# Attention phase: reordered sink and softmax work for the sliding-window group, plus filler matmuls on the tensor engine

A Trainium2 kernel in raw Bass, reviewed for correctness before it was run.

## The reference

~~~python
import math
import jax, jax.numpy as jnp
from jax import lax
import numpy as np
D_MODEL = 1024
BATCH = 1
SEQ = 1024
DEPTH = 1
DEC_BATCH = 8
DEC_SEQ = 16
PAST_LEN = 256
CHUNK = 64
QBLOCK = 128
HEAD_DIM = 64
N_HEADS = D_MODEL // HEAD_DIM
GROUP_HEADS = N_HEADS // 4
SB_HEADS = GROUP_HEADS
SWA_HEADS = GROUP_HEADS
SWA_KV_HEADS = max(1, SWA_HEADS // 2)
SWA_GROUP = SWA_HEADS // SWA_KV_HEADS
WINDOW = 128
DIFF_HEADS = GROUP_HEADS
DIFF_QK_DIM = HEAD_DIM // 2
FOX_HEADS = GROUP_HEADS
D_FF = 4 * D_MODEL
PLE_DIM = 256
NUM_BUCKETS = 32
MAX_DISTANCE = 128
T5_HEADS = SWA_HEADS + DIFF_HEADS
RMS_EPS = 1e-6
NEG_INF = -1e30
IN_WIDTHS = ((SB_HEADS * HEAD_DIM,) * 3
             + (SWA_HEADS * HEAD_DIM, SWA_KV_HEADS * HEAD_DIM, SWA_KV_HEADS * HEAD_DIM)
             + (DIFF_HEADS * HEAD_DIM,) * 3
             + (FOX_HEADS * HEAD_DIM,) * 3
             + (FOX_HEADS,))
D_IN = sum(IN_WIDTHS)
kernel_name = "hybrid_streaming_encoder_step"
def _rmsnorm(x, g):
    xf = x.astype(jnp.float32)
    y = xf * lax.rsqrt(jnp.mean(xf * xf, axis=-1, keepdims=True) + RMS_EPS)
    return (y * g.astype(jnp.float32)).astype(x.dtype)
def _t5_bucket(rel):
    nb = NUM_BUCKETS // 2
    max_exact = nb // 2
    ret = jnp.where(rel > 0, nb, 0)
    n = jnp.abs(rel)
    nf = jnp.maximum(n, 1).astype(jnp.float32)
    large = max_exact + (jnp.log(nf / max_exact) / math.log(MAX_DISTANCE / max_exact)
                         * (nb - max_exact)).astype(jnp.int32)
    large = jnp.minimum(large, nb - 1)
    return ret + jnp.where(n < max_exact, n, large)
def _t5_bias(table, q_pos, k_pos, h0, h1):
    bucket = _t5_bucket(k_pos[None, :] - q_pos[:, None])
    return jnp.moveaxis(table[:, h0:h1].astype(jnp.float32)[bucket], -1, 0)
def _sweep_queries(fn, q_pos, *q_arrays):
    sq = q_pos.shape[0]
    if sq <= QBLOCK or sq % QBLOCK:
        return fn(q_pos, *q_arrays)
    nb = sq // QBLOCK
    def to_blocks(a):
        return jnp.swapaxes(a.reshape(a.shape[0], nb, QBLOCK, *a.shape[2:]), 0, 1)
    xs = (q_pos.reshape(nb, QBLOCK),) + tuple(to_blocks(a) for a in q_arrays)
    out = lax.map(lambda args: fn(*args), xs)
    out = jnp.swapaxes(out, 0, 1)
    return out.reshape(out.shape[0], sq, *out.shape[3:])
def _stick_breaking(q, k, v, q_pos, k_pos):
    scale = HEAD_DIM ** -0.5
    kf, vf = k.astype(jnp.float32), v.astype(jnp.float32)
    def block(qp, qb):
        z = jnp.einsum('bqhd,bkhd->bhqk', qb.astype(jnp.float32), kf) * scale
        mask = k_pos[None, :] < qp[:, None]
        log_keep = jnp.where(mask, -jax.nn.softplus(z), 0.0)
        after = lax.cumsum(log_keep, axis=3, reverse=True) - log_keep
        w = jnp.where(mask, jnp.exp(jax.nn.log_sigmoid(z) + after), 0.0)
        return jnp.einsum('bhqk,bkhd->bqhd', w, vf).astype(v.dtype)
    return _sweep_queries(block, q_pos, q)
def _diff_attention(q, k, v, q_pos, k_pos, lam, table):
    scale = DIFF_QK_DIM ** -0.5
    kf, vf = k.astype(jnp.float32), v.astype(jnp.float32)
    def block(qp, qb):
        s = jnp.einsum('bqhmd,bkhmd->bmhqk', qb.astype(jnp.float32), kf) * scale
        s = s + _t5_bias(table, qp, k_pos, SWA_HEADS, T5_HEADS)
        mask = (k_pos[None, :] // CHUNK) <= (qp[:, None] // CHUNK)
        p = jax.nn.softmax(jnp.where(mask, s, NEG_INF), axis=-1)
        w = p[:, 0] - lam * p[:, 1]
        return jnp.einsum('bhqk,bkhd->bqhd', w, vf).astype(v.dtype)
    return _sweep_queries(block, q_pos, q)
def _forgetting_attention(q, k, v, q_pos, k_pos, f_q, f_k):
    scale = HEAD_DIM ** -0.5
    kf, vf = k.astype(jnp.float32), v.astype(jnp.float32)
    fk = jnp.swapaxes(f_k, 1, 2)[:, :, None, :]
    def block(qp, qb, fq):
        s = jnp.einsum('bqhd,bkhd->bhqk', qb.astype(jnp.float32), kf) * scale
        s = s + jnp.swapaxes(fq, 1, 2)[..., None] - fk
        mask = k_pos[None, :] <= qp[:, None]
        p = jax.nn.softmax(jnp.where(mask, s, NEG_INF), axis=-1)
        return jnp.einsum('bhqk,bkhd->bqhd', p, vf).astype(v.dtype)
    return _sweep_queries(block, q_pos, q, f_q)
def _swa_core(q, k, v, sinks, bias, mask):
    scale = HEAD_DIM ** -0.5
    s = jnp.einsum('...qngd,...snd->...ngqs', q.astype(jnp.float32), k.astype(jnp.float32)) * scale + bias
    s = jnp.where(mask, s, NEG_INF)
    sink = jnp.broadcast_to(sinks.astype(jnp.float32).reshape(SWA_KV_HEADS, SWA_GROUP, 1, 1),
                            s.shape[:-1] + (1,))
    p = jax.nn.softmax(jnp.concatenate([s, sink], axis=-1), axis=-1)[..., :-1]
    return jnp.einsum('...ngqs,...snd->...qngd', p, v.astype(jnp.float32)).astype(v.dtype)
def _swa_prompt(q, k, v, sinks, table):
    b, s = q.shape[:2]
    nc = s // CHUNK
    npad = WINDOW // CHUNK
    band = CHUNK * (npad + 1)
    qc = q.reshape(b, nc, CHUNK, SWA_KV_HEADS, SWA_GROUP, HEAD_DIM)
    def to_band(a):
        ap = jnp.pad(a, ((0, 0), (WINDOW, 0), (0, 0), (0, 0)))
        ac = ap.reshape(b, nc + npad, CHUNK, SWA_KV_HEADS, HEAD_DIM)
        return jnp.concatenate([ac[:, j:j + nc] for j in range(npad + 1)], axis=2)
    kb, vb = to_band(k), to_band(v)
    q_loc = jnp.arange(CHUNK)
    k_loc = jnp.arange(band) - WINDOW
    bias = _t5_bias(table, q_loc, k_loc, 0, SWA_HEADS).reshape(SWA_KV_HEADS, SWA_GROUP, CHUNK, band)
    k_abs = jnp.arange(nc)[:, None] * CHUNK - WINDOW + jnp.arange(band)[None, :]
    mask = (k_abs >= 0)[:, None, None, None, :]
    out = _swa_core(qc, kb, vb, sinks, bias, mask)
    return out.reshape(b, s, SWA_HEADS * HEAD_DIM)
def _swa_sample(q, k, v, q_pos, k_pos, sinks, table):
    b, s = q.shape[:2]
    q_chunk = q_pos[:, None] // CHUNK
    mask = ((k_pos[None, :] // CHUNK) <= q_chunk) & (k_pos[None, :] >= q_chunk * CHUNK - WINDOW)
    bias = _t5_bias(table, q_pos, k_pos, 0, SWA_HEADS).reshape(SWA_KV_HEADS, SWA_GROUP, s, -1)
    qg = q.reshape(b, s, SWA_KV_HEADS, SWA_GROUP, HEAD_DIM)
    return _swa_core(qg, k, v, sinks, bias, mask).reshape(b, s, SWA_HEADS * HEAD_DIM)
def _project(xn, w_in, b_f):
    b, s, _ = xn.shape
    parts = jnp.split(xn @ w_in, np.cumsum(IN_WIDTHS)[:-1].tolist(), axis=-1)
    aq, ak, av, bq, bk, bv, cq, ck, cv, dq, dk, dv, df = parts
    hd = lambda t, h: t.reshape(b, s, h, HEAD_DIM)
    dif = lambda t: t.reshape(b, s, DIFF_HEADS, 2, DIFF_QK_DIM)
    logf = jax.nn.log_sigmoid(df.astype(jnp.float32) + b_f.astype(jnp.float32))
    return (hd(aq, SB_HEADS), hd(ak, SB_HEADS), hd(av, SB_HEADS),
            bq, hd(bk, SWA_KV_HEADS), hd(bv, SWA_KV_HEADS),
            dif(cq), dif(ck), hd(cv, DIFF_HEADS),
            hd(dq, FOX_HEADS), hd(dk, FOX_HEADS), hd(dv, FOX_HEADS), logf)
def _layer(h, p_l, past, lam_init, g_attn, w_in, b_f, sinks, lam_q, lam_k, diff_gain, rel_bias,
           w_out, g_mlp, w_up, w_down, w_ple_gate, w_ple_proj):
    b, s, _ = h.shape
    xn = _rmsnorm(h, g_attn)
    aq, ak, av, bq, bk, bv, cq, ck, cv, dq, dk, dv, dlogf = _project(xn, w_in, b_f)
    new_b = jnp.stack([bk, bv], axis=2)
    if past is None:
        q_pos = jnp.arange(s)
        k_pos = q_pos
        a_k, a_v, c_k, c_v, d_k, d_v, lf_all = ak, av, ck, cv, dk, dv, dlogf
        b_out = _swa_prompt(bq, bk, bv, sinks, rel_bias)
        b_state = new_b[:, -min(WINDOW, s):]
    else:
        a_past, b_past, c_past, d_past, lf_past = past
        plen = a_past.shape[1]
        wk = b_past.shape[1]
        q_pos = plen + jnp.arange(s)
        k_pos = jnp.arange(plen + s)
        a_k = jnp.concatenate([a_past[:, :, 0], ak], axis=1)
        a_v = jnp.concatenate([a_past[:, :, 1], av], axis=1)
        c_k = jnp.concatenate([c_past[:, :, 0].reshape(b, plen, DIFF_HEADS, 2, DIFF_QK_DIM), ck], axis=1)
        c_v = jnp.concatenate([c_past[:, :, 1], cv], axis=1)
        d_k = jnp.concatenate([d_past[:, :, 0], dk], axis=1)
        d_v = jnp.concatenate([d_past[:, :, 1], dv], axis=1)
        lf_all = jnp.concatenate([lf_past.astype(jnp.float32), dlogf], axis=1)
        b_buf = jnp.concatenate([b_past, new_b], axis=1)
        b_kpos = jnp.arange(plen - wk, plen + s)
        b_out = _swa_sample(bq, b_buf[:, :, 0], b_buf[:, :, 1], q_pos, b_kpos, sinks, rel_bias)
        b_state = b_buf[:, -wk:]
    a_out = _stick_breaking(aq, a_k, a_v, q_pos, k_pos)
    lq, lk = lam_q.astype(jnp.float32), lam_k.astype(jnp.float32)
    lam = jnp.exp(jnp.sum(lq[0] * lk[0])) - jnp.exp(jnp.sum(lq[1] * lk[1])) + lam_init
    c_out = _diff_attention(cq, c_k, c_v, q_pos, k_pos, lam, rel_bias)
    c_out = _rmsnorm(c_out, diff_gain) * (1.0 - lam_init)
    f_cum = jnp.cumsum(lf_all, axis=1)
    d_out = _forgetting_attention(dq, d_k, d_v, q_pos, k_pos, f_cum[:, -s:], f_cum)
    o = jnp.concatenate([a_out.reshape(b, s, -1), b_out, c_out.reshape(b, s, -1),
                         d_out.reshape(b, s, -1)], axis=-1)
    h = h + o @ w_out
    hn = _rmsnorm(h, g_mlp)
    h = h + jnp.square(jax.nn.relu(hn @ w_up)) @ w_down
    h = h + jax.nn.sigmoid(h @ w_ple_gate) * (p_l @ w_ple_proj)
    state = (jnp.stack([ak, av], axis=2),
             b_state,
             jnp.stack([ck.reshape(b, s, DIFF_HEADS, HEAD_DIM), cv], axis=2),
             jnp.stack([dk, dv], axis=2),
             dlogf.astype(h.dtype))
    return h, state
def setup_inputs(seed: int = 0) -> dict:
    key = jax.random.key(seed)
    ks = jax.random.split(key, 26)
    nrm = lambda k, shape, sc: jax.random.normal(k, shape, jnp.float32) * sc
    wk = min(WINDOW, PAST_LEN)
    return {
        "x_prompt": nrm(ks[0], (BATCH, SEQ, D_MODEL), 1.0),
        "x_sample": nrm(ks[1], (DEC_BATCH, DEC_SEQ, D_MODEL), 1.0),
        "cache_a_kv": nrm(ks[2], (DEPTH, DEC_BATCH, PAST_LEN, 2, SB_HEADS, HEAD_DIM), 1.0),
        "cache_b_kv": nrm(ks[3], (DEPTH, DEC_BATCH, wk, 2, SWA_KV_HEADS, HEAD_DIM), 1.0),
        "cache_c_kv": nrm(ks[4], (DEPTH, DEC_BATCH, PAST_LEN, 2, DIFF_HEADS, HEAD_DIM), 1.0),
        "cache_d_kv": nrm(ks[5], (DEPTH, DEC_BATCH, PAST_LEN, 2, FOX_HEADS, HEAD_DIM), 1.0),
        "cache_d_logf": jax.nn.log_sigmoid(2.0 + nrm(ks[6], (DEPTH, DEC_BATCH, PAST_LEN, FOX_HEADS), 0.5)),
        "p_prompt": nrm(ks[7], (DEPTH, BATCH, SEQ, PLE_DIM), 1.0),
        "p_sample": nrm(ks[8], (DEPTH, DEC_BATCH, DEC_SEQ, PLE_DIM), 1.0),
        "g_attn": 1.0 + nrm(ks[9], (DEPTH, D_MODEL), 0.05),
        "w_in": nrm(ks[10], (DEPTH, D_MODEL, D_IN), D_MODEL ** -0.5),
        "b_f": 2.0 + nrm(ks[11], (DEPTH, FOX_HEADS), 0.1),
        "swa_sinks": nrm(ks[12], (DEPTH, SWA_HEADS), 0.5),
        "lam_q": nrm(ks[13], (DEPTH, 2, DIFF_QK_DIM), 0.1),
        "lam_k": nrm(ks[14], (DEPTH, 2, DIFF_QK_DIM), 0.1),
        "diff_gain": 1.0 + nrm(ks[15], (DEPTH, HEAD_DIM), 0.05),
        "rel_bias": nrm(ks[16], (NUM_BUCKETS, T5_HEADS), 0.1),
        "w_out": nrm(ks[17], (DEPTH, D_MODEL, D_MODEL), D_MODEL ** -0.5),
        "g_mlp": 1.0 + nrm(ks[18], (DEPTH, D_MODEL), 0.05),
        "w_up": nrm(ks[19], (DEPTH, D_MODEL, D_FF), D_MODEL ** -0.5),
        "w_down": nrm(ks[20], (DEPTH, D_FF, D_MODEL), D_FF ** -0.5),
        "w_ple_gate": nrm(ks[21], (DEPTH, D_MODEL, D_MODEL), D_MODEL ** -0.5),
        "w_ple_proj": nrm(ks[22], (DEPTH, PLE_DIM, D_MODEL), PLE_DIM ** -0.5),
        "g_final": 1.0 + nrm(ks[23], (D_MODEL,), 0.05),
    }
def reference(x_prompt, x_sample, cache_a_kv, cache_b_kv, cache_c_kv, cache_d_kv, cache_d_logf,
              p_prompt, p_sample, g_attn, w_in, b_f, swa_sinks, lam_q, lam_k, diff_gain, rel_bias,
              w_out, g_mlp, w_up, w_down, w_ple_gate, w_ple_proj, g_final):
    hp, hs = x_prompt, x_sample
    sp_all, ss_all = [], []
    for i in range(DEPTH):
        lam_init = 0.8 - 0.6 * math.exp(-0.3 * i)
        lw = (g_attn[i], w_in[i], b_f[i], swa_sinks[i], lam_q[i], lam_k[i], diff_gain[i], rel_bias,
              w_out[i], g_mlp[i], w_up[i], w_down[i], w_ple_gate[i], w_ple_proj[i])
        hp, sp = _layer(hp, p_prompt[i], None, lam_init, *lw)
        past = (cache_a_kv[i], cache_b_kv[i], cache_c_kv[i], cache_d_kv[i], cache_d_logf[i])
        hs, ss = _layer(hs, p_sample[i], past, lam_init, *lw)
        sp_all.append(sp)
        ss_all.append(ss)
    y_prompt = _rmsnorm(hp, g_final)
    y_sample = _rmsnorm(hs, g_final)
    a_kv_prompt = jnp.stack([t[0] for t in sp_all])
    a_kv_sample = jnp.stack([t[0] for t in ss_all])
    b_kv_prompt = jnp.stack([t[1] for t in sp_all])
    b_kv_sample = jnp.stack([t[1] for t in ss_all])
    c_kv_prompt = jnp.stack([t[2] for t in sp_all])
    c_kv_sample = jnp.stack([t[2] for t in ss_all])
    d_kv_prompt = jnp.stack([t[3] for t in sp_all])
    d_kv_sample = jnp.stack([t[3] for t in ss_all])
    d_logf_prompt = jnp.stack([t[4] for t in sp_all])
    d_logf_sample = jnp.stack([t[4] for t in ss_all])
    return (y_prompt, y_sample, a_kv_prompt, a_kv_sample, b_kv_prompt, b_kv_sample,
            c_kv_prompt, c_kv_sample, d_kv_prompt, d_kv_sample, d_logf_prompt, d_logf_sample)
_drawn_inputs = setup_inputs
def setup_inputs(seed=0):
    import zlib
    import numpy as np
    out = dict(_drawn_inputs(seed))
    spreads = {}
    factors = {'cache_d_logf': 6.569, 'swa_sinks': 8.0, 'lam_q': 3.683, 'lam_k': 6.49, 'diff_gain': 3.221}
    for name, (base, spread) in spreads.items():
        noise = np.random.default_rng([zlib.crc32(name.encode()), seed]).standard_normal(out[name].shape)
        drawn = base * np.exp(spread * noise) if base else spread * noise
        out[name] = __import__('jax').numpy.asarray(drawn.astype(out[name].dtype))
    for name, factor in factors.items():
        out[name] = (out[name] * factor).astype(out[name].dtype)
    return out
~~~

## The kernel before

This version passed the check below.

Parts that the change does not touch are left out, as marked.

~~~python
from contextlib import ExitStack
import concourse.bass as bass
from concourse import mybir
F32 = mybir.dt.float32
F32R = mybir.dt.float32r
ALU = mybir.AluOpType
ACT = mybir.ActivationFunctionType
AX = mybir.AxisListType
P = 128
D = 1024
SEQ = 1024
DEC_B, DEC_S, PAST = 8, 16, 256
TILES = (SEQ + DEC_B * DEC_S) // P
SAMPLE = TILES - 1
KD = D // P
HD = 64
D_IN = 2820
CHUNKS = 6
GT = 3 * P
NG = TILES // 3
CR = 2
D_FF = 4096
FB = 512
NFB = D_FF // FB
PLE = 256
KP = PLE // P
EPS = 1e-6
NEG = -1e30
LAM_INIT = 0.2
BAND = 384
RAW = 4
SLOTS = 8
C_ID, C_QB, C_SA, C_CA, C_CM, C_BM = 0, 128, 256, 384, 512, 768
C_QH, C_TSA, C_TCA, C_DG, C_BK, C_BK4, C_END = 1024, 1040, 1056, 1072, 1088, 1216, 1248
V_COL = {"A": 0, "B": 256, "C": 384, "D": 640}
GROUPS = "ABCD"
HALF = {"A": HD, "B": HD, "C": HD // 2, "D": HD}
SCALE = {g: HALF[g] ** -0.5 for g in GROUPS}
DF_COL = 2816
def encoder(nc, i, o):
    with ExitStack() as ctx:
        def sem(name):
            return ctx.enter_context(nc.semaphore(name))
        vrows = nc.dram_tensor("value_rows", (TILES * P, 896), F32).ap()
        PARTS = ("hi", "lo")
        q2 = {g: [nc.dram_tensor(f"q_turned_{g}_{n}", (2 * P, TILES * P), F32).ap() for n in PARTS] for g in GROUPS}
        k2 = {g: [nc.dram_tensor(f"k_turned_{g}_{n}", ((1 if g == "B" else 2) * P, TILES * P), F32).ap() for n in PARTS] for g in GROUPS}
        kc2 = {g: [nc.dram_tensor(f"k_cache_turned_{g}_{n}", ((1 if g == "B" else 2) * P, DEC_B * (P if g == "B" else PAST)), F32).ap()
                   for n in PARTS] for g in GROUPS}
        heads = nc.dram_tensor("head_rows", (TILES * P, D), F32).ap()
        toep = nc.dram_tensor("bias_rows", (8, P * BAND), F32).ap()
        fcum_p = nc.dram_tensor("fcum_prompt", (4, SEQ), F32).ap()
        fcum_q = nc.dram_tensor("fcum_queries", (4, P, TILES), F32).ap()
        fcum_s = nc.dram_tensor("fcum_sample", (DEC_B, 4, PAST + DEC_S), F32).ap()
        cst = ctx.enter_context(nc.sbuf_tensor("cst", [P, P], F32))
        ident = cst[:, :]
        WH = [ctx.enter_context(nc.sbuf_tensor("w_hi_even", [P, SLOTS, 512], F32R)), None]
        WL = [ctx.enter_context(nc.sbuf_tensor("w_lo_even", [P, SLOTS, 512], F32R)), None]
        wraw = ctx.enter_context(nc.sbuf_tensor("w_raw", [P, RAW, 512], F32))
# ... lines 60 to 83 left out
        def turn(n, src, TP, half):
            if n:
                nc.tensor.wait_ge(x_lo, 2 * (n - 1) + half + 1)
            for k in range(4):
                last = nc.tensor.transpose(TP[half][:, k * P:(k + 1) * P], src[:, (4 * half + k) * P:(4 * half + k + 1) * P], ident)
# ... lines 89 to 99 left out
        msk = both.enter_context(nc.sbuf_tensor("masks", [P, C_END], F32))
        lam = both.enter_context(nc.sbuf_tensor("lam", [P, 4], F32))
        dg = both.enter_context(nc.sbuf_tensor("diff_gain_rows", [P, HD], F32))
        with ExitStack() as mem:
            def sb(name, shape, dt=F32):
                return mem.enter_context(nc.sbuf_tensor(name, shape, dt))
            WH[1], WL[1] = sb("w_hi_odd_a", [P, SLOTS, 512], F32R), sb("w_lo_odd_a", [P, SLOTS, 512], F32R)
            XH = sb("xt_hi", [P, TILES, KD, P], F32R)
            XL = sb("xt_lo", [P, TILES, KD, P], F32R)
# ... lines 109 to 119 left out
            TP = [mem.enter_context(nc.psum_tensor(f"tp{x}", [P, 512], F32)) for x in range(2)]
            M = [mem.enter_context(nc.psum_tensor(f"mm{x}", [P, 512], F32)) for x in range(3)]
# ... lines 122 to 144 left out
            ps = mem.enter_context(nc.psum_tensor("gate_ps", [P, 512], F32))
            pc = mem.enter_context(nc.psum_tensor("gate_pc", [P, 512], F32))
# ... lines 147 to 160 left out
            BLOCKS = ((388, ((512, 256), (1152, 128), (DF_COL, 4))), (512, ((0, 512),)), (384, ((768, 384),)),
                      (512, ((1280, 512),)), (512, ((2048, 512),)), (512, ((1792, 256), (2560, 256))))
            PIECES = {"A": (("k", 0, 256), ("q", 0, 0), ("k", 1, 384), ("q", 1, 128)),
                      "B": (("k", 0, 256), ("q", 0, 0), ("q", 1, 128))}
            PIECES["C"] = PIECES["D"] = PIECES["A"]
            QK = [(1 + x, g, kind, pair, col, n) for x, g in enumerate(GROUPS) for kind, pair, col in PIECES[g] for n in range(NG)]
            FIRST_QK, FIRST_V2 = TILES, TILES + len(QK)
            TURNS = {m: [] for m in range(len(QK))}
            CACHE_LOADS = []
# ... lines 170 to 178 left out
            TURN_LIST = [(m, u) for m in range(len(QK)) for u in TURNS[m]]
            TURN_AT = {u: x for x, (_, u) in enumerate(TURN_LIST)}
            NTURN = len(TURN_LIST)
# ... lines 182 to 189 left out
            with nc.Block() as block:
                @block.sync
                def _(sp):
# ... lines 193 to 248 left out
                    sp.wait_ge(z_v, 3)
                    sp.dma_start(o["d_logf_prompt"].rearrange("(t p) h -> p t h", p=P), gl[:, 0:SAMPLE, :]).then_inc(z_out, 16)
                    sp.dma_start(o["d_logf_sample"], gl[:, SAMPLE, :]).then_inc(z_out, 16)
                    sp.wait_ge(z_v, 8)
                    sp.dma_start(fcum_p, fps).then_inc(z_out, 16)
# ... lines 254 to 260 left out
                def _(pool):
# ... lines 262 to 265 left out
                    def k_rows_out(x):
                        _, u = TURN_LIST[x]
                        f = u[1]
                        if u[0] == "k" and x + 1 == k_turned(f):
# ... lines 270 to 272 left out
                            if g == "B":
                                nc.gpsimd.dma_start(o["b_kv_prompt"][:, 0:P], krow[:, SAMPLE - 1, :]).then_inc(st_k, 16)
                                nc.gpsimd.dma_start(o["b_kv_sample"].rearrange("(b n) c -> b n c", b=DEC_B)[:, P - DEC_S:P, 0:P],
                                                    krow[:, SAMPLE, :]).then_inc(st_k, 16)
                            else:
                                nc.gpsimd.dma_start(o[f"{g.lower()}_kv_prompt"].rearrange("(t p) c -> p t c", p=P)[:, :, own],
                                                    krow[:, 0:SAMPLE, :]).then_inc(st_k, 16)
                                nc.gpsimd.dma_start(o[f"{g.lower()}_kv_sample"][:, own], krow[:, SAMPLE, :]).then_inc(st_k, 16)
                    for t in range(TILES):
                        values_out(t, t, 0, 384)
# ... lines 283 to 293 left out
                def _(act):
                    def square(t):
                        act.wait_ge(xr_in[t % 2], 16 * (t // 2 + 1))
                        if t >= 2:
                            act.wait_ge(turn_full, 2 * (t - 1))
                        nc.scalar.activation(xn[:, t % 2, :], xr[:, t % 2, :], ACT.Square, accum_out=ss[:, t:t + 1]).then_inc(sq, 1)
                        act.wait_ge(ms_d, t + 1)
                        nc.scalar.activation(rm[:, t:t + 1], ms[:, t:t + 1], ACT.Sqrt).then_inc(rm_d, 1)
                    def gates():
                        act.wait_ge(z_v, 1)
                        nc.scalar.activation(ga[:, :, :], gx[:, :, :], ACT.Abs).then_inc(z_a, 1)
                        act.wait_ge(z_a, 1)
                        nc.scalar.activation(ga[:, :, :], ga[:, :, :], ACT.Exp, scale=-1.0).then_inc(z_a, 1)
                        act.wait_ge(z_a, 2)
                        nc.scalar.activation(ga[:, :, :], ga[:, :, :], ACT.Ln, bias=1.0).then_inc(z_a, 1)
                    def split(b, k, unit):
                        if BLOCKS[b][1][1:]:
# ... lines 311 to 385 left out
                    for t in range(TILES):
                        if t == 4:
                            gates()
                        if t == 8:
                            act.wait_ge(l_v, 2)
                            nc.scalar.activation(lam[:, 2:4], lam[:, 0:2], ACT.Exp).then_inc(l_a, 1)
                        values_hi(TILES + t, FIRST_V2 + t, 512)
                @block.vector
                def _(dve):
# ... lines 395 to 459 left out
                    nc.vector.tensor_tensor(new[:, :, :], msk[:, C_BK4:C_END].rearrange("p (b h) -> p b h", b=DEC_B),
                                            gl[:, SAMPLE, :].unsqueeze(1).broadcast_to((P, DEC_B, 4)), ALU.mult).then_inc(z_v, 1)
                    dve.wait_ge(z_pe, 1)
                    for half in range(2):
# ... lines 464 to 484 left out
                def _(pe):
                    def gate_rows():
# ... lines 487 to 493 left out
                        nc.tensor.matmul(ps[0:32, PAST:PAST + DEC_S], new[:, :, :].rearrange("p b h -> p (b h)"),
                                         msk[:, C_DG:C_DG + DEC_S], start=True, stop=True).then_inc(z_pe, 1)
                    def gate_columns():
                        pe.wait_ge(z_v, 8)
                        for t in range(SAMPLE):
                            nc.tensor.transpose(pc[:, 4 * t:4 * t + 4], fps[:, t * P:(t + 1) * P], ident[0:4, 0:4])
                        pe.wait_ge(z_v, 9)
                        nc.tensor.matmul(pc[:, 4 * SAMPLE:4 * TILES], fsb[:, :], msk[0:32, C_QH:C_QH + 4], start=True, stop=True).then_inc(z_pe, 1)
                    def table_row(h):
                        if h == 0:
# ... lines 504 to 506 left out
                        if h >= 2:
                            pe.wait_ge(t_row, h - 1)
                        nc.tensor.matmul(TP[h % 2][:, 0:BAND], tabw[:, h, :], onehot[:, :], start=True, stop=True).then_inc(t_mm, 1)
                    def bank_free(unit):
                        n = unit - 3
# ... lines 512 to 578 left out
        B_OUT, B_MLP = CHUNKS, CHUNKS + 2
        B_GATE = B_MLP + 2 * NFB
        N_OUT, N_MLP, N_FIN = TILES, 2 * TILES, 3 * TILES
# ... lines 582 to 595 left out
        with ExitStack() as mem:
            def sb(name, shape, dt=F32):
                return mem.enter_context(nc.sbuf_tensor(name, shape, dt))
            W = 1024
# ... lines 600 to 620 left out
            S = [mem.enter_context(nc.psum_tensor(f"scores{x}", [P, W], F32)) for x in range(2)]
            TB = [mem.enter_context(nc.psum_tensor(f"turns{x}", [P, 512], F32)) for x in range(3)]
            OP = mem.enter_context(nc.psum_tensor("outs", [P, 512], F32))
# ... lines 624 to 626 left out
            NAMES = {
# ... lines 628 to 653 left out
            JOBS = [(g, h) for pair in ("AB", "CD") for h in range(4) for g in pair]
            NT = TILES * len(JOBS)
# ... lines 656 to 676 left out
            UNITS = [(i, m) for i in range(NT) for m in range(2 if group(i) == "C" else 1)]
            UNIT = {u: n for n, u in enumerate(UNITS)}
# ... lines 679 to 684 left out
            def score_before(u):
                return max((x for x in range(u % 2, u, 2) if set(halves(x)) & set(halves(u))), default=-1)
            def tiles_before(i, groups):
                return sum(group(x) in groups for x in range(i))
            def units_before(u, groups):
                return sum(group(x) in groups for x, _ in UNITS[:u])
            ORDER = []
            for i_ in range(NT):
                ORDER += [("tile", i_, b) for b in range(0, blocks(i_), 4)]
            WHERE = {c: n for n, c in enumerate(ORDER)}
# ... lines 695 to 716 left out
            def wait_weights(eng, i):
# ... lines 718 to 721 left out
                else:
                    after(eng, "e_ready", units_before(UNIT[(i, 0)], "BCD") + 1)
            def unit_at(name, i, m):
                return units_before(UNIT[(i, m)], "BCD") + 1
            def weight_buffers(i):
                x = 2 * (i % 2)
                return (x, x + 1) if group(i) in "AC" else (x + i // 2 % 2,)
            def wait_weights_free(eng, i):
                wait_tile_turned(eng, max((k for k in range(i) if set(weight_buffers(k)) & set(weight_buffers(i))), default=-1))
            def probs(i):
                return pr[weight_buffers(i)[0]]
# ... lines 733 to 742 left out
            def evacuate_tile(eng, copy, i):
                for b in banks(i, eng is nc.scalar):
# ... lines 745 to 747 left out
                    after(eng, "o_full", max(i - 1, 0))
                    copy(pt[i % 2][:, b * P:b * P + k], TB[n % 3][:, 0:k]).then_inc(q[f"read{n % 3}"], 1)
            with nc.Block() as block:
                @block.sync
                def _(sp):
                    def body():
                        for job, (g, h) in enumerate(JOBS):
# ... lines 755 to 775 left out
                            for m in range(HD // half):
                                of_q, at_hi, at_lo = bass.ds(HD * h + half * m, half), 2 * half * m, 2 * half * m + half
                                of_k = bass.ds(HD * kvh + half * m, half)
                                if job == 0:
                                    for cols, loaded in ((slice(0, 512), first_in), (slice(512, TILES * P), done)):
                                        for part, to in ((0, at_hi), (1, at_lo)):
                                            sp.dma_start(kt[to:to + half, x, cols].bitcast(F32), k2[g][part][of_k, cols]).then_inc(loaded, 16)
                                            sp.dma_start(qt[0][to:to + half, x, cols].bitcast(F32), q2[g][part][of_q, cols]).then_inc(loaded, 16)
                                        for part, to in ((1, at_hi), (0, at_lo)):
                                            sp.dma_start(qt[1][to:to + half, x, cols].bitcast(F32), q2[g][part][of_q, cols]).then_inc(loaded, 16)
                                    continue
                                for part, to in ((0, at_hi), (1, at_lo)):
                                    sp.dma_start(kt[to:to + half, x, :].bitcast(F32), k2[g][part][of_k, :]).then_inc(done, 16)
                                    sp.dma_start(qt[0][to:to + half, x, :].bitcast(F32), q2[g][part][of_q, :]).then_inc(done, 16)
                                for part, to in ((1, at_hi), (0, at_lo)):
# ... lines 791 to 808 left out
                def _(pool):
# ... lines 810 to 819 left out
                    def spread_operands(job):
# ... lines 821 to 827 left out
                        for part in range(2):
                            nc.gpsimd.tensor_copy(by_sequence(qz[part][:, e, :])[:, :, 0:DEC_S],
                                                  by_sequence(qt[part][:, e, SEQ:SEQ + P])).then_inc(q["spread"], 1)
                        nc.gpsimd.tensor_copy(ks[:, e, :, n:n + DEC_S], by_sequence(kt[:, e, SEQ:SEQ + P])).then_inc(q["spread"], 1)
                    def norm(job):
                        b, e = job % 2, nth(job)
# ... lines 834 to 836 left out
                        after(pool, "n_rstd", e + 1)
                        nc.gpsimd.tensor_tensor(x, x, st_[:, 52:52 + TILES].unsqueeze(2).broadcast_to((P, TILES, HD)), ALU.mult).then_inc(q["n_scaled"], 1)
                        after(pool, "n_scaled", e + 1)
                        nc.gpsimd.tensor_tensor(x, x, dg[:, :].unsqueeze(1).broadcast_to((P, TILES, HD)), ALU.mult).then_inc(q["n_done"], 1)
# ... lines 841 to 850 left out
                def _(act):
                    nc.scalar.preload_act_table_set("natural_log_exp_and_others")
                    def softplus(i):
                        k = tiles_before(i, "A") + 1
                        b, z = pr[weight_buffers(i)[1]][:, 0:keys(i)], score(i, 0)[:, 0:keys(i)]
                        after(act, "s_full", UNIT[(i, 0)] + 1)
                        if i >= 2 and group(i - 2) != "A":
                            wait_weights_free(act, i)
                        nc.scalar.activation(b, z, ACT.Abs).then_inc(q["a_abs"], 1)
                        after(act, "a_abs", k)
                        nc.scalar.activation(b, b, ACT.Exp, scale=-1.0).then_inc(q["a_exp"], 1)
                        after(act, "a_exp", k)
                        nc.scalar.activation(b, b, ACT.Ln, bias=1.0).then_inc(q["a_ln"], 1)
                    def stick_weights(i):
                        after(act, "a_logw", tiles_before(i, "A") + 1)
                        wait_weights_free(act, i)
                        nc.scalar.activation(probs(i)[:, 0:keys(i)], cs[i % 2][:, 0:keys(i)], ACT.Exp).then_inc(q["a_ready"], 1)
                    def exponentials(i):
                        g, x, n = group(i), i % 2, keys(i)
                        for m in range(2 if g == "C" else 1):
                            mx, sm = (24 + 2 * x + m, 28 + 2 * (i % 4) + m) if g == "C" else (x, 8 + i % 4)
                            src = probs(i) if gated(i) else score(i, m)
                            act.wait_ge(q["m_ready"], unit_at("m_ready", i, m))
                            if m == 0:
                                wait_weights_free(act, i)
                            if g == "B":
                                nc.scalar.activation(st_[:, 12 + i % 4:13 + i % 4], hs[:, odd(i):odd(i) + 1], ACT.Exp,
                                                     bias=st_[:, mx:mx + 1]).then_inc(q["b_sink"], 1)
                            nc.scalar.activation(pr[weight_buffers(i)[m]][:, 0:n], src[:, 0:n], ACT.Exp, bias=st_[:, mx:mx + 1],
                                                 accum_out=st_[:, sm:sm + 1]).then_inc(q["e_ready"], 1)
                    def norm(e):
                        after(act, "n_mean", e + 1)
                        nc.scalar.activation(st_[:, 52:52 + TILES], st_[:, 52:52 + TILES], ACT.Ln).then_inc(q["n_ln"], 1)
                        after(act, "n_ln", e + 1)
                        nc.scalar.activation(st_[:, 52:52 + TILES], st_[:, 52:52 + TILES], ACT.Exp, scale=-0.5).then_inc(q["n_rstd"], 1)
                    def store(job):
                        (g, h), x = JOBS[job], job % 2
                        if g == "C":
                            after(act, "n_done", nth(job) + 1)
                        else:
                            after(act, "o_read", TILES * (job + 1))
                        act.dma_start(heads[:, 256 * GROUPS.index(g) + HD * h:256 * GROUPS.index(g) + HD * h + HD].rearrange("(t p) d -> p t d", p=P),
                                      ob[:, x, :, :]).then_inc(q[f"stored{x}"], 16)
                    def body():
                        softplus(0)
                        for s in range(NT + 4):
                            if 1 <= s <= NT and group(s - 1) == "A":
                                stick_weights(s - 1)
                            g = group(s) if s < NT else None
                            if 2 <= s < NT + 2:
                                evacuate_tile(nc.scalar, nc.scalar.copy, s - 2)
                            if s >= 3 and is_sample(s - 3):
# ... lines 903 to 921 left out
                def _(dve):
                    nc.vector.tensor_copy(ident_r[:, :], ident).then_inc(a_set, 1)
                    nc.vector.tensor_copy(tri_r[:, :], msk[:, C_SA:C_SA + 2 * P]).then_inc(a_set, 1)
                    for part in range(2):
                        nc.vector.memset(qz[part][:, :, :].bitcast(F32), 0.0).then_inc(a_set, 1)
                    dve.wait_ge(a_set, 4)
                    def sample_gates(job):
                        e = job % 2
                        small_loaded(dve, job)
                        nc.vector.tensor_scalar(bs[:, e, :], bs[:, e, :], fq[:, e, SAMPLE:TILES], -1.0, ALU.subtract, ALU.mult).then_inc(q["f_gates"], 1)
                        after(dve, "f_gates", nth(job) + 1)
                        new = bs[:, e, PAST:PAST + DEC_S]
                        nc.vector.tensor_tensor(new, new, msk[:, C_TCA:C_TCA + DEC_S], ALU.add).then_inc(q["f_ready"], 1)
                    def bias(job):
                        g, e = JOBS[job][0], job % 2
                        k = of_bias(job) + 1
# ... lines 938 to 950 left out
                        nc.vector.tensor_tensor(bil[:, e, :], bi[:, e, :], bih[:, e, :], ALU.subtract).then_inc(q["bias_ready"], 1)
                    def stick_breaking(i):
                        n, x, k = keys(i), i % 2, tiles_before(i, "A")
                        b, c, z = pr[weight_buffers(i)[1]][:, 0:n], cs[x][:, 0:n], score(i, 0)[:, 0:n]
# ... lines 955 to 960 left out
                        nc.vector.tensor_tensor(c, z, c, ALU.subtract).then_inc(q["a_logw"], 1)
                    def maximum(i):
                        g, x, n = group(i), i % 2, keys(i)
                        for m in range(2 if g == "C" else 1):
# ... lines 965 to 974 left out
                            if g != "B":
                                nc.vector.tensor_reduce(st_[:, col:col + 1], src[:, 0:n], AX.X, ALU.max, negate=True).then_inc(q["m_ready"], 1)
                            else:
                                nc.vector.tensor_reduce(st_[:, 40 + i % 4:41 + i % 4], src[:, 0:n], AX.X, ALU.max, negate=True).then_inc(q["b_max"], 1)
                    def maximum_with_sink(i):
                        after(dve, "b_max", tiles_before(i, "B") + 1)
                        nc.vector.tensor_tensor(st_[:, i % 2:i % 2 + 1], st_[:, 40 + i % 4:41 + i % 4], nhs[:, odd(i):odd(i) + 1], ALU.min).then_inc(q["m_ready"], 1)
                    def sum1_reciprocal(i):
                        x, sum1 = i % 2, 29 + 2 * (i % 4)
                        dve.wait_ge(q["e_ready"], unit_at("e_ready", i, 1))
                        nc.vector.reciprocal(st_[:, 16 + x:17 + x], st_[:, sum1:sum1 + 1]).then_inc(q["c_recip"], 1)
                    def map_factor(i):
                        x, sum0 = i % 2, 28 + 2 * (i % 4)
                        after(dve, "c_recip", tiles_before(i, "C") + 1)
                        nc.vector.scalar_tensor_tensor(st_[:, 18 + x:19 + x], st_[:, sum0:sum0 + 1], lam[:, 1:2], st_[:, 16 + x:17 + x],
                                                       ALU.mult, ALU.mult).then_inc(q["c_lam"], 1)
                    def combine(i):
                        x, n = i % 2, keys(i)
                        p0, p1 = pr[2 * x][:, 0:n], pr[2 * x + 1][:, 0:n]
                        after(dve, "c_lam", tiles_before(i, "C") + 1)
                        nc.vector.scalar_tensor_tensor(p0, p1, st_[:, 18 + x:19 + x], p0, ALU.mult, ALU.add).then_inc(q["c_ready"], 1)
                    def sum_with_sink(i):
                        dve.wait_ge(q["e_ready"], unit_at("e_ready", i, 0))
                        nc.vector.tensor_tensor(st_[:, 44 + i % 4:45 + i % 4], st_[:, 8 + i % 4:9 + i % 4], st_[:, 12 + i % 4:13 + i % 4], ALU.add).then_inc(q["o_sum"], 1)
                    def sum_reciprocal(i):
                        if group(i) == "B":
                            col = 44 + i % 4
                            after(dve, "o_sum", tiles_before(i, "B") + 1)
                        else:
                            col = 28 + 2 * (i % 4) if group(i) == "C" else 8 + i % 4
                            dve.wait_ge(q["e_ready"], unit_at("e_ready", i, 0))
                        nc.vector.reciprocal(st_[:, 48 + i % 4:49 + i % 4], st_[:, col:col + 1]).then_inc(q["o_recip"], 1)
                    def out(i):
                        g, e, t, x = group(i), odd(i), i % TILES, i % 2
                        dst, src = ob[:, e, t, :], OP[:, HD * x:HD * (x + 1)]
                        after(dve, "o_full", i + 1)
                        if t == 0:
                            after(dve, f"stored{e}", 16 * (i // TILES // 2))
                        if g == "A":
                            nc.vector.tensor_copy(dst, src).then_inc(q["o_read"], 1)
                            return
                        after(dve, "o_recip", tiles_before(i, "BCD") + 1)
                        nc.vector.tensor_scalar(dst, src, st_[:, 48 + i % 4:49 + i % 4], None, ALU.mult).then_inc(q["o_read"], 1)
                    def norm(e):
                        ssq = st_[:, 52:52 + TILES]
                        after(dve, "n_sq", e + 1)
                        nc.vector.tensor_reduce(ssq, osq[:, :, :], AX.X, ALU.add).then_inc(q["n_sum"], 1)
                        after(dve, "n_sum", e + 1)
                        nc.vector.tensor_scalar(ssq, ssq, 1.0 / HD, EPS, ALU.mult, ALU.add).then_inc(q["n_mean"], 1)
                    def body():
                        for s in range(NT + 4):
                            of_c = 1 <= s <= NT and group(s - 1) == "C"
                            g_out = group(s - 3) if 3 <= s < NT + 3 else None
                            a_out = g_out == "A" and not is_sample(s - 3)
                            if 2 <= s < NT + 2 and group(s - 2) == "A":
                                evacuate_tile(nc.vector, nc.vector.tensor_copy, s - 2)
                            if a_out:
                                out(s - 3)
                            if g_out == "B":
                                sum_with_sink(s - 3)
                            if s < NT:
                                (stick_breaking if group(s) == "A" else maximum)(s)
                            if of_c:
                                sum1_reciprocal(s - 1)
                            if g_out in ("B", "C", "D"):
                                sum_reciprocal(s - 3)
                            if s < NT and group(s) == "B":
                                maximum_with_sink(s)
                            if of_c:
                                map_factor(s - 1)
                            if of_c:
                                combine(s - 1)
                            if 3 <= s < NT + 3 and not a_out:
                                out(s - 3)
                            nxt = s // TILES + 1
                            if s % TILES == 7 and nxt < len(JOBS) and JOBS[nxt][0] != "A":
                                (sample_gates if JOBS[nxt][0] == "D" else bias)(nxt)
                            if s >= 6 and is_sample(s - 6) and group(s - 6) == "C":
                                norm(nth((s - 6) // TILES))
                    body()
                    for k in range(RAW):
                        split_lo(B_OUT, k)
                @block.tensor
                def _(pe):
                    pe.wait_ge(a_set, 4)
                    def carry_wait():
# ... lines 1061 to 1076 left out
                    def scores(i):
# ... lines 1078 to 1093 left out
                        for x in befores:
# ... lines 1095 to 1098 left out
                            elif x == max(befores):
                                pe.wait_ge(q["e_ready"], unit_at("e_ready", *UNITS[x]))
                        if is_sample(i):
                            for b in range(DEC_B):
# ... lines 1103 to 1120 left out
                    def turn_back(i):
                        after(pe, "ot_read", i // TILES + 1)
                        after(pe, "o_read", i)
                        nc.tensor.transpose(OP[:, HD * (i % 2):HD * (i % 2 + 1)], ot[:, :], ident[0:HD, 0:HD]).then_inc(q["o_full"], 1)
                    def turn_tile(i):
                        wait_weights(pe, i)
                        src = probs(i)
                        for b in range(0, blocks(i), 4):
                            n = WHERE[("tile", i, b)]
                            wait_read(pe, n - 3)
                            for y in range(b, min(b + 4, blocks(i))):
                                block_src = src[:, y * P:(y + 1) * P]
                                if is_sample(i) and y == cached(group(i)):
                                    after(pe, "bd_ready", i // TILES + 1)
                                    block_src = bd[:, :]
                                last = nc.tensor.transpose(TB[n % 3][:, (y - b) * P:(y - b + 1) * P], block_src, ident)
                            last.then_inc(q["turned"], 1)
                    def values(i):
# ... lines 1139 to 1142 left out
                        for b in range(0, nb, 4):
                            wait_read(pe, WHERE[("tile", i, b)])
                        after(pe, "o_read", i)
                        if i % TILES == 0 and JOBS[i // TILES][1] % 2 == 0:
                            after(pe, f"v_in{e}", 32 * pairs_loaded(i // TILES))
                        if not is_sample(i):
                            for y in range(nb):
                                last = nc.tensor.matmul(dst, w[:, y * P:(y + 1) * P], vr[:, e, first_block(i) + y, own], start=y == 0, stop=y == nb - 1)
                            last.then_inc(q["o_full"], 1)
                            return
                        o_t = OP[0:HD, P:2 * P]
                        nc.tensor.matmul(o_t, vr[:, e, SAMPLE, own], w[:, c * P:(c + 1) * P], start=True, stop=False, skip_group_check=True)
                        for b in range(DEC_B):
                            for y in range(c):
                                last = nc.tensor.matmul(o_t[:, DEC_S * b:DEC_S * (b + 1)], vc[:, e, b * c + y, own],
                                                        w[:, y * P + DEC_S * b:y * P + DEC_S * (b + 1)], start=False,
                                                        stop=(b, y) == (DEC_B - 1, c - 1), skip_group_check=True)
                        last.then_inc(q["ot_full"], 1)
                    def body():
                        scores(0)
                        for s in range(NT + 2):
                            if s + 1 < NT:
                                scores(s + 1)
                            if 1 <= s <= NT:
                                turn_tile(s - 1)
                            if s >= 3 and is_sample(s - 3):
                                turn_back(s - 3)
                            if s >= 2:
                                values(s - 2)
                        turn_back(NT - 1)
                    body()
        both.close()
        XT = ctx.enter_context(ExitStack())
        WH[1] = XT.enter_context(nc.sbuf_tensor("w_hi_odd_b", [P, SLOTS, 512], F32R))
        WL[1] = XT.enter_context(nc.sbuf_tensor("w_lo_odd_b", [P, SLOTS, 512], F32R))
        XH = XT.enter_context(nc.sbuf_tensor("xt2_hi", [P, TILES, KD, P], F32R))
        XL = XT.enter_context(nc.sbuf_tensor("xt2_lo", [P, TILES, KD, P], F32R))
        H = XT.enter_context(nc.sbuf_tensor("h_rows", [P, TILES, D], F32))
        h_add = sem("h_added")
        with ExitStack() as mem:
            def sb(name, shape, dt=F32):
                return mem.enter_context(nc.sbuf_tensor(name, shape, dt))
            hr = sb("head_rows_in", [P, 2, D])
            xr = sb("residual_rows", [P, 2, 512])
            hn = sb("h_normed", [P, 2, D])
            gB = sb("g_mlp_rows", [P, D])
            sts = sb("h_stats", [P, 4, TILES])
            TP = [mem.enter_context(nc.psum_tensor(f"otp{x}", [P, 512], F32)) for x in range(2)]
            M = [mem.enter_context(nc.psum_tensor(f"omm{x}", [P, 512], F32)) for x in range(3)]
# ... lines 1192 to 1196 left out
            with nc.Block() as block:
# ... lines 1198 to 1220 left out
                def _(act):
# ... lines 1222 to 1229 left out
                    for t in range(TILES):
                        if t < SLOTS:
                            split_hi(B_MLP, t, free=(mm_full, TILES))
                        act.wait_ge(h_add, TILES + t + 1)
                        nc.scalar.activation(hn[:, t % 2, :], H[:, t, :], ACT.Square, accum_out=sts[:, 0, t:t + 1]).then_inc(sq, 1)
                        act.wait_ge(mean, t + 1)
                        nc.scalar.activation(sts[:, 2, t:t + 1], sts[:, 1, t:t + 1], ACT.Sqrt).then_inc(root, 1)
# ... lines 1237 to 1301 left out
        with ExitStack() as mem:
            def sb(name, shape, dt=F32):
                return mem.enter_context(nc.sbuf_tensor(name, shape, dt))
            GROUP = 3
            FT = FB // P
            TH = sb("hidden_hi", [P, 2, FT, GT], F32R)
            TL = sb("hidden_lo", [P, 2, FT, GT], F32R)
            R = sb("hidden_rows", [P, 2, GT])
            U = [mem.enter_context(nc.psum_tensor(f"up{x}", [P, 512], F32)) for x in range(FT)]
            DN = [mem.enter_context(nc.psum_tensor(f"down{x}", [P, D], F32)) for x in range(2)]
# ... lines 1312 to 1462 left out
        S_PLE = (B_GATE + 1) * SLOTS
        S_GATE1 = S_PLE + 2 * KP
        with ExitStack() as mem:
            def sb(name, shape, dt=F32):
                return mem.enter_context(nc.sbuf_tensor(name, shape, dt))
            PWH = sb("w_ple_hi", [P, 2 * KP, 512], F32R)
            PWL = sb("w_ple_lo", [P, 2 * KP, 512], F32R)
            PTH = sb("p_hi", [P, KP, P], F32R)
            PTL = sb("p_lo", [P, KP, P], F32R)
# ... lines 1472 to 1475 left out
            TP = mem.enter_context(nc.psum_tensor("ftp", [P, D], F32))
            TPs = [TP[:, 0:512], TP[:, 512:1024]]
            PP = mem.enter_context(nc.psum_tensor("fpp", [P, 512], F32))
            GP = [mem.enter_context(nc.psum_tensor(f"fgate{x}", [P, 512], F32)) for x in range(2)]
            LP = [mem.enter_context(nc.psum_tensor(f"fple{x}", [P, 512], F32)) for x in range(2)]
# ... lines 1481 to 1484 left out
            NH = 2 * TILES
            with nc.Block() as block:
# ... lines 1487 to 1504 left out
                def _(act):
# ... lines 1506 to 1510 left out
                    def final(t):
                        act.wait_ge(h_d, TILES + t + 1)
                        nc.scalar.activation(TP[:, :], H[:, t, :], ACT.Square, accum_out=sts[:, 0, t:t + 1]).then_inc(sq, 1)
                        act.wait_ge(mean, t + 1)
                        nc.scalar.activation(sts[:, 2, t:t + 1], sts[:, 1, t:t + 1], ACT.Sqrt).then_inc(root, 1)
# ... lines 1516 to 1596 left out
_SHAPES = {
# ... lines 1598 to 1605 left out
_OUTS = [
# ... lines 1607 to 1637 left out
def kernel(**inputs):
# ... lines 1639 to 1644 left out
    i = {n: nc.dram_tensor(n, a.shape, F32, kind="ExternalInput").ap() for n, a in arrays.items()}
    o = {n: nc.dram_tensor(n, s, F32, kind="ExternalOutput").ap() for n, s, _ in _OUTS}
# ... lines 1647 to 1650 left out
~~~

## The change

The change shortens the critical path of the sliding-window (B) tiles. Vector computes the row maximum and its sink minimum before it sums an older tile, and Scalar runs the main exponential ahead of the one-column sink exponential. `sum_with_sink` now waits on `b_sink`, the later of the two results it adds. A new `keep_moving` issues a few throwaway matmuls per tile into the transpose bank that will be used next, so that the PE array stays busy and its clock stays at the high rate.

~~~diff
--- before.py
+++ after.py
@@ -872,13 +872,13 @@
                             src = probs(i) if gated(i) else score(i, m)
                             act.wait_ge(q["m_ready"], unit_at("m_ready", i, m))
                             if m == 0:
                                 wait_weights_free(act, i)
+                            nc.scalar.activation(pr[weight_buffers(i)[m]][:, 0:n], src[:, 0:n], ACT.Exp, bias=st_[:, mx:mx + 1],
+                                                 accum_out=st_[:, sm:sm + 1]).then_inc(q["e_ready"], 1)
                             if g == "B":
                                 nc.scalar.activation(st_[:, 12 + i % 4:13 + i % 4], hs[:, odd(i):odd(i) + 1], ACT.Exp,
                                                      bias=st_[:, mx:mx + 1]).then_inc(q["b_sink"], 1)
-                            nc.scalar.activation(pr[weight_buffers(i)[m]][:, 0:n], src[:, 0:n], ACT.Exp, bias=st_[:, mx:mx + 1],
-                                                 accum_out=st_[:, sm:sm + 1]).then_inc(q["e_ready"], 1)
                     def norm(e):
                         after(act, "n_mean", e + 1)
                         nc.scalar.activation(st_[:, 52:52 + TILES], st_[:, 52:52 + TILES], ACT.Ln).then_inc(q["n_ln"], 1)
                         after(act, "n_ln", e + 1)
@@ -993,9 +993,9 @@
                         p0, p1 = pr[2 * x][:, 0:n], pr[2 * x + 1][:, 0:n]
                         after(dve, "c_lam", tiles_before(i, "C") + 1)
                         nc.vector.scalar_tensor_tensor(p0, p1, st_[:, 18 + x:19 + x], p0, ALU.mult, ALU.add).then_inc(q["c_ready"], 1)
                     def sum_with_sink(i):
-                        dve.wait_ge(q["e_ready"], unit_at("e_ready", i, 0))
+                        after(dve, "b_sink", tiles_before(i, "B") + 1)
                         nc.vector.tensor_tensor(st_[:, 44 + i % 4:45 + i % 4], st_[:, 8 + i % 4:9 + i % 4], st_[:, 12 + i % 4:13 + i % 4], ALU.add).then_inc(q["o_sum"], 1)
                     def sum_reciprocal(i):
                         if group(i) == "B":
                             col = 44 + i % 4
@@ -1029,18 +1029,18 @@
                             if 2 <= s < NT + 2 and group(s - 2) == "A":
                                 evacuate_tile(nc.vector, nc.vector.tensor_copy, s - 2)
                             if a_out:
                                 out(s - 3)
+                            if s < NT:
+                                (stick_breaking if group(s) == "A" else maximum)(s)
+                            if s < NT and group(s) == "B":
+                                maximum_with_sink(s)
                             if g_out == "B":
                                 sum_with_sink(s - 3)
-                            if s < NT:
-                                (stick_breaking if group(s) == "A" else maximum)(s)
                             if of_c:
                                 sum1_reciprocal(s - 1)
                             if g_out in ("B", "C", "D"):
                                 sum_reciprocal(s - 3)
-                            if s < NT and group(s) == "B":
-                                maximum_with_sink(s)
                             if of_c:
                                 map_factor(s - 1)
                             if of_c:
                                 combine(s - 1)
@@ -1157,8 +1157,15 @@
                                 last = nc.tensor.matmul(o_t[:, DEC_S * b:DEC_S * (b + 1)], vc[:, e, b * c + y, own],
                                                         w[:, y * P + DEC_S * b:y * P + DEC_S * (b + 1)], start=False,
                                                         stop=(b, y) == (DEC_B - 1, c - 1), skip_group_check=True)
                         last.then_inc(q["ot_full"], 1)
+                    def keep_moving(i):
+                        g, t = group(i), i % TILES
+                        wide = 4 <= t < SAMPLE
+                        n = WHERE[("tile", i, 0)]
+                        wait_read(pe, n - 3)
+                        for _ in range({"A": 3 if t >= 3 else 1, "B": 2, "C": 7 if wide else 3, "D": 0}[g]):
+                            nc.tensor.matmul(TB[n % 3][:, :], ident_r[:, :], kt[:, odd(i), 0:512], start=True, stop=True, skip_group_check=True)
                     def body():
                         scores(0)
                         for s in range(NT + 2):
                             if s + 1 < NT:
@@ -1168,8 +1175,10 @@
                             if s >= 3 and is_sample(s - 3):
                                 turn_back(s - 3)
                             if s >= 2:
                                 values(s - 2)
+                            if 3 <= s < NT:
+                                keep_moving(s)
                         turn_back(NT - 1)
                     body()
         both.close()
         XT = ctx.enter_context(ExitStack())
~~~

## The check

The check is the build for the chip, then a run in the instruction-level simulator with its race detector on. The run must end, and the outputs must be finite and agree with the reference within bounds. The ways it can end:

A. it passes
B. a data race: two accesses to the same memory (SBUF, PSUM or DRAM) that nothing orders, a PSUM bank conflict among them
C. a semaphore race: a wait that different increments can meet, or an increment or clear that is not ordered with a wait and can change what the wait sees
D. deadlock or hang: instructions wait on each other for ever, whether the build finds the cycle, the simulator stops, or the run times out
E. NaN or inf turns up in an output or on the way
F. wrong values: finite, but they differ from the reference by more than the check allows
G. a read of memory that was never written or still holds another tile's data, or an access out of bounds
H. the build refuses the kernel: no space, an operand or instruction that the hardware rules do not allow, or a check of the builder such as low-precision accumulation
I. the chip stops the program with an error

## The review, before the run

**1. `st_[:, i % 2]`, the negated maximum of B tiles (least trust).**
- The writer is `maximum_with_sink(s)` on Vector. The readers are both exponentials of tile s on Scalar, through `bias=st_[:, mx:mx + 1]` with `mx = i % 2`.
- The column is two deep. Inside a nine-tile B job, tile s overwrites what tile s-2's exponentials read.
- Before the change the sink exponential came first and the main one last. `e_ready` of s-2 therefore covered both reads. It can reach Vector through `scores(s)` and `s_full`, or through a wait inside `maximum`.
- A `b_sink` wait alone could not have guarded the old order, because the main exponential ran after it. The old guard must have been `e_ready` of s-2 or something later on Scalar.
- Now the sink exponential follows the instruction that raises `e_ready`, so its read lies outside that guard.
- For the third tile s of a B job, later Scalar increments do not help:
  - Evacuation of tile s-3, an A sample tile with a single bank, happens in Vector trip s-1, so it adds no Scalar increment. It reaches PE in `values(s-3)`, after `scores(s)` was issued. On Vector, `out(s-3)` comes after `maximum_with_sink(s)`.
  - Evacuation of s-4 precedes `exponentials(s-2)`.
  - The new `b_sink` wait in Vector trip s covers only s-3 and now stands after the write. Trip s-1 covers s-4.
- Example with s=11, the third tile of job 1: the Vector write of `st_[:, 1]` and tile 9's sink read of `st_[:, 1]` have no chain between them in the shown code. In time the read will usually win, so values may be right, but an ordering check sees an unguarded write after read.

**2. `hs[:, odd(i)]`.** The sink exponential reads it. If the next load of that column is released by `e_ready` of the job's last tile, the same gap opens. The release is not shown.

**3. `kt` read by `keep_moving`.**
- `kt[:, odd(i), 0:512]` is read in trip s after `scores(s+1)`, and the filler matmuls carry no increment.
- For the last tile of a job, `scores` is issued one trip earlier. The fillers of t=7 and t=8 therefore run after that job's final `s_full`.
- If the SP reload of this slot for job+2 waits on `s_full`, its DMA races with these reads. If it waits on `o_full`, it is safe. That line is not shown.

**4. TB banks.** Safe. The fillers write `TB[n % 3]` for the first block of tile s, after `wait_read(pe, n - 3)`. A tile has at most eight blocks, hence at most two bank groups, so n-3 belongs to tile s-2 or earlier. The later transposes are on PE in program order, and the copies wait for `turned`.

**5. Deadlock.** None found. `values(s-2)` in the same trip already waits for all of tile s-2's reads, so the new wait adds no dependency. `b_sink` of s-3 needs `m_ready` of s-3, three trips back.

**6. Counts.** `b_sink` rises once per B tile, and `tiles_before(i, "B") + 1` matches. `e_ready` still rises once per unit.

**7. Sums.** Column `8 + i % 4` is written by the main exponential, which precedes the sink on the in-order Scalar engine, so `b_sink` covers both addends. Reuse four tiles later is gated by `m_ready`, which Vector raises after the read.

**8. Shapes and initial data.** The filler output is [128, 512] fp32, exactly one bank, which the Trainium skill's PSUM page gives as the limit. `ident_r` is covered by `a_set` ≥ 4. All 128 rows of `kt` are loaded for every group, including C's four 32-row parts. The filler result is overwritten or never read.

**9. Numerics.** Unchanged.

Escapes for item 1 would be a redundant stronger wait in the lines left out, such as the hidden part of `maximum`, or a detector that looks only at actual times.

Chances: A 0.20, B 0.71, C 0.02, D 0.02, E 0.01, F 0.01, G 0.01, H 0.02, I 0.00.
Forecast: B.

## The result

The version failed with a data race.

~~~text
RaceCondition: Single-core race (core 0)
WRITE(stats) without proper synchronization with prior op READ(stats) which is Activation instruction #391, but this WRITE is only synchronized with Activation instructions through #390.
Prior Instruction I-4109 : ACT Activation out=[dt.float32@stats_set+13:[[64, 128], [1, 1]]] in=[dt.float32@head_scalar_set+1:[[2, 128], [1, 1]], dt.float32@stats_set+1:[[64, 128], [1, 1]], 1, 0] func=ActivationFunctionType.Exp  update:S[att_b_sink]++1
Current Instruction I-5461 : DVE TensorTensor wait:S[att_b_max]>=3 out=[dt.float32@stats_set+1:[[64, 128], [1, 1]]] in=[dt.float32@stats_set+43:[[64, 128], [1, 1]], dt.float32@head_scalar_negated_set+1:[[2, 128], [1, 1]]] op=AluOpType.min  update:S[att_m_ready]++1
~~~

## The repair

A later version passed the same check. Against the failing version:

~~~diff
--- before.py
+++ after.py
@@ -972,18 +972,19 @@
                                 nc.vector.scalar_tensor_tensor(src[:, 0:n], score(i, m)[:, 0:n], fq[:, odd(i), i % TILES:i % TILES + 1], cs[odd(i)][:, 0:n],
                                                                ALU.add, ALU.subtract).then_inc(q["f_scores"], 1)
                                 after(dve, "f_scores", sum(gated(y) for y in range(i + 1)))
                             if g != "B":
                                 nc.vector.tensor_reduce(st_[:, col:col + 1], src[:, 0:n], AX.X, ALU.max, negate=True).then_inc(q["m_ready"], 1)
                             else:
                                 nc.vector.tensor_reduce(st_[:, 40 + i % 4:41 + i % 4], src[:, 0:n], AX.X, ALU.max, negate=True).then_inc(q["b_max"], 1)
                     def maximum_with_sink(i):
                         after(dve, "b_max", tiles_before(i, "B") + 1)
+                        after(dve, "b_sink", tiles_before(i, "B") - 1)
                         nc.vector.tensor_tensor(st_[:, i % 2:i % 2 + 1], st_[:, 40 + i % 4:41 + i % 4], nhs[:, odd(i):odd(i) + 1], ALU.min).then_inc(q["m_ready"], 1)
                     def sum1_reciprocal(i):
                         x, sum1 = i % 2, 29 + 2 * (i % 4)
                         dve.wait_ge(q["e_ready"], unit_at("e_ready", i, 1))
                         nc.vector.reciprocal(st_[:, 16 + x:17 + x], st_[:, sum1:sum1 + 1]).then_inc(q["c_recip"], 1)
                     def map_factor(i):
                         x, sum0 = i % 2, 28 + 2 * (i % 4)
                         after(dve, "c_recip", tiles_before(i, "C") + 1)
                         nc.vector.scalar_tensor_tensor(st_[:, 18 + x:19 + x], st_[:, sum0:sum0 + 1], lam[:, 1:2], st_[:, 16 + x:17 + x],
~~~

## Why

**The fault.** The first hunk of the change swaps two Scalar instructions in `exponentials`. Both read the same statistics column through `bias=st_[:, mx:mx + 1]`, where `mx = i % 2` for a B tile. The column is therefore two tiles deep: `maximum_with_sink(i)` on Vector rewrites what tile i-2's exponentials read.

In the passing version the sink exponential (`b_sink`) came first and the main one (`e_ready`) second. A wait that reached `e_ready` of tile i-2 covered both reads. After the swap the sink read comes after the instruction that raises `e_ready`, so the old chain stops one instruction short.

**The message, counted out.** `JOBS` begins A, B and `TILES` is 9, so the B tiles of job 1 are 9 to 17.
- The writer waits on `att_b_max` >= 3. Since `after(dve, "b_max", tiles_before(i, "B") + 1)` gives 3 when two B tiles came before, it is tile 11. Its input is column 40 + 11 % 4 = 43 and its output column 11 % 2 = 1, as printed.
- The reader writes column 13 = 12 + 9 % 4 and raises `att_b_sink`. It is tile 9's sink exponential, reading column 9 % 2 = 1.
- The write is "only synchronized with Activation instructions through #390", and the reader is #391. In code order the instruction just before the sink exponential is tile 9's main exponential. That fits the swap exactly, though the message does not name #390.

**Why the new `b_sink` wait does not help.** In trip s, `sum_with_sink(s - 3)` waits only for tile s-3, and now stands after `maximum_with_sink(s)`. The previous trip covered s-4. In trip 11 no such wait has run at all: `sum_with_sink` first runs at s = 12, because tile 8 belongs to A.

**The repair.** One line is added before the write: `after(dve, "b_sink", tiles_before(i, "B") - 1)`. For tile 11 it asks for 1, which is tile 9's increment. From a job's third tile on it asks for tile i-2's.

At the first tile of a later B job the count alone is one short. Tile 27 asks for 8, while column 1 was last read by tile 17, the ninth. There the program order of Vector covers it: `sum_with_sink(17)` waited for 9 at s = 20.

This is a cure. The increment comes from the reading instruction itself, and the wait stands directly before the overwrite.

**What has nothing to do with it.** The repair leaves `keep_moving`, the new place of `maximum_with_sink` and the wait in `sum_with_sink` as they were, and that version passed. Leaving `maximum_with_sink` in its old place would not have helped, because the `b_sink` wait above it reached only tile s-3. The wait in `sum_with_sink` suits the new order: `b_sink` now follows both addends on one in-order engine.

Restoring the old Scalar order, together with the `e_ready` wait in `sum_with_sink`, should also close the gap (not run).

**Not settled.** The path by which `e_ready` of tile i-2 reaches Vector lies partly in lines left out. The likely one runs through `scores(i)`, where PE waits on `e_ready` of the unit that used that score buffer before.

## On a chip

The engines are independent processors and unsynchronised access to shared memory is a real hazard, as the Trainium skill's architecture overview states, so an early write would make tile 9's sink term use tile 11's maximum: finite but wrong normalisation. If the likely path above is the real one, a scores matmul and a row reduction still lie between `e_ready` of tile 9 and the write, while the read directly follows the main exponential on Scalar, so the read would be expected to win most of the time. No chip run is shown.

## The review in hindsight

The review was right in letter and in place. The deciding step was: "Now the sink exponential follows the instruction that raises `e_ready`, so its read lies outside that guard." It came from asking which semaphore had protected the two-deep column before the swap, and inferring that the old guard had to be `e_ready` of s-2 or something later on Scalar.

It then checked the nearby waits by trip, finding that the new `b_sink` wait "covers only s-3 and now stands after the write". Its example, s = 11 against tile 9 on `st_[:, 1]`, is the pair in the tool message.

Two further suspicions, `hs` in item 2 and the `kt` reads of `keep_moving` in item 3, were left conditional on lines not printed. The repaired version keeps both as they were and passed, so in that version neither was a fault that this check reports. The clearances of the TB banks, the counts and deadlock agree with that pass.

## What to carry to other kernels

When two instructions on one engine are reordered, list what each reads as well as what it writes, and check whether an existing semaphore was covering the other's read only because it came last. For a scratch column reused every two tiles, find the wait before the overwrite that reaches the last reader of tile i-2; a wait for tile i-3, or one that stands after the write, does not guard it. Small operands such as a bias column need this release as much as large tiles do.
